# A change to a kernel

A Trainium2 kernel in raw Bass for eight cores. Each change is traced through the code before it is run; then its result is given, and at the end why.

## The inputs

From the reference program:

~~~python
D_MODEL = 1024
BATCH = 16
SEQ = 2048
DEPTH = 1
MEM_LEN = 256
D_S5 = D_MODEL // 2
D_LRU = D_MODEL - D_S5
S5_GROUP = 16
S5_GROUPS = D_S5 // S5_GROUP
S5_STATE = 64
LRU_HEADS = 8
LRU_HEAD_DIM = D_LRU // LRU_HEADS
CONV_WIDTH = 4
LRU_C = 8.0
D_FF = 4 * D_MODEL
CA_HEADS = 4
CA_HEAD_DIM = D_MODEL // CA_HEADS
D_IN = D_S5 + 2 * D_LRU
ALPHA = (2 * DEPTH) ** 0.25
BETA = (8 * DEPTH) ** -0.25
LN_EPS = 1e-5
RMS_EPS = 1e-6
def setup_inputs(seed: int = 0) -> dict:
    key = jax.random.key(seed)
    ks = iter(jax.random.split(key, 48))
    nrm = lambda shape, s: s * jax.random.normal(next(ks), shape, jnp.float32)
    L = DEPTH
    x = jax.random.normal(next(ks), (BATCH, SEQ, D_MODEL), jnp.float32)
    mem = jax.random.normal(next(ks), (BATCH, MEM_LEN, D_MODEL), jnp.float32)
    n = jnp.arange(S5_STATE, dtype=jnp.float32)
    s5_a_re = -0.5 + nrm((L, S5_GROUPS, S5_STATE), 0.01)
    s5_a_im = jnp.pi * n + nrm((L, S5_GROUPS, S5_STATE), 0.01)
    s5_log_dt = jax.random.uniform(next(ks), (L, S5_GROUPS), jnp.float32,
                                   math.log(1e-3), math.log(1e-1))
    u_a = jax.random.uniform(next(ks), (L, D_LRU), jnp.float32, 0.9, 0.999)
    a0 = u_a ** (1.0 / LRU_C)
    lru_lambda = jnp.log(a0) - jnp.log1p(-a0)
    return {
        "x": x,
        "mem": mem,
        "ln_in_g": 1.0 + nrm((D_MODEL,), 0.02),
        "ln_in_b": nrm((D_MODEL,), 0.02),
        "w_in": nrm((L, D_MODEL, D_IN), D_MODEL ** -0.5),
        "s5_a_re": s5_a_re,
        "s5_a_im": s5_a_im,
        "s5_log_dt": s5_log_dt,
        "s5_b_re": nrm((L, S5_GROUPS, S5_STATE, S5_GROUP), (2.0 * S5_GROUP) ** -0.5),
        "s5_b_im": nrm((L, S5_GROUPS, S5_STATE, S5_GROUP), (2.0 * S5_GROUP) ** -0.5),
        "s5_c_re": nrm((L, S5_GROUPS, S5_GROUP, S5_STATE), (2.0 * S5_STATE) ** -0.5),
        "s5_c_im": nrm((L, S5_GROUPS, S5_GROUP, S5_STATE), (2.0 * S5_STATE) ** -0.5),
        "s5_d": nrm((L, S5_GROUPS, S5_GROUP), 1.0),
        "s5_w_glu": nrm((L, D_S5, D_S5), D_S5 ** -0.5),
        "s5_b_glu": nrm((L, D_S5), 0.02),
        "conv_w": nrm((L, CONV_WIDTH, D_LRU), CONV_WIDTH ** -0.5),
        "conv_b": nrm((L, D_LRU), 0.02),
        "lru_w_a": nrm((L, LRU_HEADS, LRU_HEAD_DIM, LRU_HEAD_DIM), LRU_HEAD_DIM ** -0.5),
        "lru_b_a": nrm((L, LRU_HEADS, LRU_HEAD_DIM), 0.02),
        "lru_w_x": nrm((L, LRU_HEADS, LRU_HEAD_DIM, LRU_HEAD_DIM), LRU_HEAD_DIM ** -0.5),
        "lru_b_x": nrm((L, LRU_HEADS, LRU_HEAD_DIM), 0.02),
        "lru_lambda": lru_lambda,
        "g_s5": 1.0 + nrm((L, D_S5), 0.02),
        "g_lru": 1.0 + nrm((L, D_LRU), 0.02),
        "w_mix_out": nrm((L, D_MODEL, D_MODEL), BETA * D_MODEL ** -0.5),
        "ln1_g": 1.0 + nrm((L, D_MODEL), 0.02),
        "ln1_b": nrm((L, D_MODEL), 0.02),
        "mem_ln_g": 1.0 + nrm((L, D_MODEL), 0.02),
        "mem_ln_b": nrm((L, D_MODEL), 0.02),
        "w_q": nrm((L, D_MODEL, D_MODEL), D_MODEL ** -0.5),
        "w_k": nrm((L, D_MODEL, D_MODEL), D_MODEL ** -0.5),
        "w_v": nrm((L, D_MODEL, D_MODEL), BETA * D_MODEL ** -0.5),
        "w_o": nrm((L, D_MODEL, D_MODEL), BETA * D_MODEL ** -0.5),
        "ln2_g": 1.0 + nrm((L, D_MODEL), 0.02),
        "ln2_b": nrm((L, D_MODEL), 0.02),
        "w_ff1": nrm((L, D_MODEL, D_FF), BETA * D_MODEL ** -0.5),
        "w_ff2": nrm((L, D_FF, D_MODEL), BETA * D_FF ** -0.5),
        "ln3_g": 1.0 + nrm((L, D_MODEL), 0.02),
        "ln3_b": nrm((L, D_MODEL), 0.02),
    }
~~~

## The kernel

This version passes the check below. Parts that the changes do not touch are left out, as marked.

~~~python
import math
import numpy as np
import concourse.bass as bass
import concourse.mybir as mybir
from concourse.bass_utils import run_bass_kernel_spmd
F32 = mybir.dt.float32
BF16 = mybir.dt.bfloat16
AF = mybir.ActivationFunctionType
ALU = mybir.AluOpType
NCORES = 8
D = 1024
SEQ = 2048
NTOK = 4096
# ... lines 14 to 16 left out
LN_EPS = 1e-5
RMS_EPS = 1e-6
NT = 512
NCH = NTOK // NT
PI = math.pi
VC = {}
# ... lines 23 to 65 left out
class Count:
# ... lines 67 to 69 left out
    def mark(self, ins):
        self.value += 1
        ins.then_inc(self.sem, 1)
        return self.sem, self.value
# ... lines 74 to 81 left out
def build_program():
    nc = bass.Bass("TRN2", target_bir_lowering=False)
    PE, ACT, DVE, POOL, SP = nc.tensor, nc.scalar, nc.vector, nc.gpsimd, nc.sync
    S = Sems(nc)
# ... lines 86 to 98 left out
    for name, n in [("in", 3), ("k", 2), ("v", 2), ("glu", 1), ("mix", 2), ("q", 2), ("o", 2), ("ff1a", 4), ("ff2a", 4),
                    ("ff1b", 4), ("ff2b", 4)]:
        cols = 2048 if name == "glu" else 4096
        W32[name] = din("w_" + name, [n, 128, cols])
        WBF[name] = nc.dram_tensor("bf_" + name, [n, 128, cols], BF16).ap()
    outT = nc.dram_tensor("outT", [D, NTOK], F32, kind="ExternalOutput").ap()
    xT_v = xT.rearrange("(kt p) n -> p kt n", p=128)
    memT_v = memT.rearrange("(kt p) n -> p kt n", p=128)
    outT_v = outT.rearrange("(kt p) n -> p kt n", p=128)
# ... lines 108 to 111 left out
    bank = [nc.alloc_psum_tensor(f"bank{i}", [128, 512], F32) for i in range(8)]
    ar = Arena(nc, nc.sbuf_base + 31 - (nc.sbuf_base + 31) % 32)
    vecs = ar.new("vecs", [128, NV], F32)
    ones_ln = ar.new("ones_ln", [128, 128], BF16)
# ... lines 116 to 147 left out
    VV = ar.new("VV", [128, 2, D], BF16)
    at_r = ar.at
    R = [ar.new(f"R{i}", [128, 8, NT], F32) for i in range(2)]
    ba = ar.new("ba", [128, 8, NT], BF16)
    bb = ar.new("bb", [128, 8, NT], BF16)
    E = ar.new("E", [128, 4, NT], BF16)
    at_xm = ar.at
    x_mean = ar.new("x_mean", [128, NT], F32)
    x_t = ar.new("x_t", [128, NT], F32)
    h2b = ar.new("h2b", [128, 8, NT], BF16)
    ffb = ar.new("ffb", [128, 16, NT], BF16)
# ... lines 159 to 162 left out
    y_mean = ar.new("y_mean", [128, NT], F32)
    y_t = ar.new("y_t", [128, NT], F32)
# ... lines 165 to 167 left out
    yxb = ar.new("yxb", [128, 4, NT], BF16)
    ar.at = at_xm
    P = [ar.new(f"P{i}", [128, 4, MEM], BF16) for i in range(2)]
    ar.at = at_ysq
    ysq = ar.new("ysq", [128, 8, NT], BF16)
# ... lines 173 to 182 left out
    NX = [(xt, n_xb, UG, hb)] + [(R[1], xb1, sq1, hb1)] + [(xt, n_xb, UG, hb)] * (NCH - 2)
    U = UG[:, 0:4]
# ... lines 185 to 249 left out
    def vc(name, i):
        c = VC[name] + i
        return vecs[:, c:c + 1]
    def periods(f, x, y, z, each):
        live = {"f": f, "x": (step for n in range(NCH) for step in x(n)),
                "y": (step for n in range(NCH) for step in y(n)), "z": (step for n in range(NCH) for step in z(n))}
        for s in FIRST + [s for s in SCHED if s != "z"] + 5 * SCHED + LAST:
            assert next(live[s], "end") != "end", s
            each()
        for s in "fxyz":
            assert next(live[s], "end") == "end", s
    def mixers(f):
        return (step for n in range(1, NCH) for step in f(n))
    def prologue(f, ahead):
        for i, _ in enumerate(f(0)):
            yield i + 1
            if i + 1 in AHEAD:
# ... lines 267 to 272 stand in the diff
    BX = Banks(bank[3:6])
    BY = Banks(bank[0:3])
    def claim(banks, key, sem, value):
        i = banks.n % len(banks.banks)
        banks.n += 1
        if banks.free[i] is not None:
            PE.wait_ge(*banks.free[i])
        banks.free[i] = (S[sem], value)
        banks.table[key] = banks.banks[i]
        return banks.banks[i]
# ... lines 283 to 287 left out
    def landing(kind):
        which = ("cast" if kind == "cast" else "ring") + str(len(landed) % 4)
        loads[which] = loads.get(which, 0) + 1
        landed.append((S[which], 16 * loads[which]))
    def ring_take(name, k, sem, value):
        n = len(tiles)
        if name in ("b", "c"):
            tiles.append(((sc_b if name == "b" else sc_c)[k], name, None, (S[sem], value)))
        elif name in ("k", "v"):
            tiles.append((W32[name][k], "cast", None, (S[sem], value)))
        elif (name, k) in kept:
            tiles.append((WBF[name][k], kept[name, k], None, (S[sem], value)))
        else:
            kept[name, k] = n
            tiles.append((W32[name][k], "cast", WBF[name][k], (S[sem], value)))
        landing(tiles[n][1])
        PE.wait_ge(*landed[n])
# ... lines 305 to 318 stand in the diff
        for step in prologue(pe_f, ahead):
            if step == 13:
                pe_setup_in()
                pe_setup_lags()
            elif step == 18:
                pe_setup_shifts()
            elif step == 25:
                bm = claim(BX, "mm", "m_mean", 2)
                bq = claim(BX, "mq", "m_var", 1)
                stats("m_", 0, bm, bq, m_xb, 1, m_sq, 2)
            elif 34 <= step < 50:
# ... lines 330 to 332 left out
    def pe_setup_in():
        PE.wait_ge(S["d_ident"], 16)
        PE.wait_ge(S["su_G"], 4)
        for q in range(16):
            b = claim(BY, ("T", q), "su_T", q + 1)
            for half in range(2):
                for ri in range(2):
                    c0 = 256 * half + 128 * ri
                    ins = PE.transpose(b[:, c0:c0 + 128], Gall[:, ri, q, half].rearrange("p a b -> p (a b)"), ident[:])
            ins.then_inc(S["su_tr"], 1)
    def pe_setup_lags():
        PE.wait_ge(S["su_F0"], 1)
        for i in range(2):
            b = claim(BY, ("Z", i), "su_zd", i + 1)
            for q8 in range(8):
                q = 8 * i + q8
                for half in range(2):
                    c0 = 64 * q8 + 32 * half
                    for ri in range(2):
                        ins = PE.matmul(b[:, c0:c0 + 32], Gall[:, ri, q, half].rearrange("p a b -> p (a b)"),
                                        F0[:, ri, q, :], start=ri == 0, stop=ri == 1)
            ins.then_inc(S["su_zp"], 1)
    def pe_setup_shifts():
        PE.wait_ge(S["consts"], 3)
        PE.wait_ge(S["su_zd"], 2)
        for j in range(4):
            for i in range(3):
                b = claim(BY, ("W", j, i), "su_w", 3 * j + i + 1)
                for to in range(4):
                    up = (96, 96, 128)[i] - 32 * to
                    ins = PE.matmul(b[:].rearrange("p (q s) -> p q s", q=4)[:, :, 32 * to:32 * to + 32], wide[:, up:up + 128],
                                    Zs[:, 4 * j:4 * j + 4, (1, 0, 0)[i], :], start=True, stop=True)
                ins.then_inc(S["su_wp"], 1)
    kv_w = [None]
    def pe_memory(g):
# ... lines 368 to 372 left out
        for kt in range(8):
            if g < 8:
                w = kv_w[0][:].rearrange("p (g kt c) -> p g kt c", g=4, kt=8)
                ins = PE.matmul(b[:], w[:, g % 4, kt, :], memb[:, kt, :], start=kt == 0, stop=kt == 7)
            else:
                w = kv_w[0][:].rearrange("p (kt c) -> p kt c", kt=8)
                ins = PE.matmul(b[:], memb[:, kt, g % 4 * 128:g % 4 * 128 + 128], w[:, kt, :], start=kt == 0, stop=kt == 7)
        ins.then_inc(S["kv_mm"], 1)
    def pe_linear(banks, key, name, rhs, mm, ev, n0):
        for m in range(W32[name].shape[0] * 4):
# ... lines 383 to 385 left out
            for kt in range(8):
                ins = PE.matmul(b[:], w[:, m % 4, kt, :], rhs(kt), start=kt == 0, stop=kt == 7)
# ... lines 388 to 390 left out
    def pe_states_in(n, j, w):
        b = claim(BF, ("B", n, j), "st_ab", 4 * n + j + 1)
        for kq in range(4):
            for ri in range(2):
                for half in range(2):
                    c0 = 256 * ri + 64 * kq
                    ins = PE.matmul(b[:, c0:c0 + 64], w[:, 4 * (j % 2) + kq, half, ri, :],
                                    U4[:, j, kq, 64 * half:64 * half + 64], start=half == 0, stop=half == 1)
        ins.then_inc(S["st_ps"], 1)
    def pe_states_out(n, j):
# ... lines 401 to 412 left out
        for kq in range(4):
            for half in range(2):
# ... lines 415 to 418 left out
                for ri in range(2):
                    ins = PE.matmul(o, wf[:, kq, half, ri, :], Hprev[:, j, ri, kq, :], start=False, stop=ri == 1)
# ... lines 421 to 426 left out
    def pe_glu(n, w, m0):
        for m in (m0, m0 + 1):
            b = claim(BF, ("g", n, m), "sg", 4 * n + m + 1)
            for kt in range(4):
                ins = PE.matmul(b[:], w[:, kt, m * 128:(m + 1) * 128], U[:, kt, :], start=kt == 0, stop=kt == 3)
# ... lines 432 to 439 left out
    def pe_rms(f, n, sq4):
        b = claim(BF, (f, n), f + "var", n + 1)
        PE.wait_ge(S[f + "sq"], n + 1)
        for t in range(4):
            ins = PE.matmul(b[:], ones_rms[:], sq4[:, t, :], start=t == 0, stop=t == 3)
        ins.then_inc(S[f + "ps"], 1)
    def pe_f(n):
        x, xb, sq, h = NX[n]
# ... lines 448 to 451 left out
        bm = claim(norm_banks(n), ("nm", n), "n_mean", 2 * (n + 1))
        bq = claim(norm_banks(n), ("nq", n), "n_var", n + 1)
        stats("n_", n, bm, bq, xb, n + 1, sq, 2 * (n + 1))
        yield
        for _ in range(4):
# ... lines 457 to 493 left out
        for _ in range(4):
# ... lines 495 to 515 left out
    def pe_scores(n, hd):
        PE.wait_ge(S["q_ev"], 8 * n + 2 * hd + 2)
        for i in range(2):
            b = claim(BX, ("s", n, hd, i), "ex", 16 * n + 4 * hd + 2 * i + 2)
            for tb in (2 * i, 2 * i + 1):
                for kk in range(2):
                    ins = PE.matmul(b[:, 256 * (tb % 2):256 * (tb % 2) + 256], bb[:, 2 * hd + kk, tb * 128:(tb + 1) * 128],
                                    KT[:, 2 * hd + kk, :], start=kk == 0, stop=kk == 1)
            ins.then_inc(S["sc"], 1)
    def pe_probs(n, hd):
# ... lines 526 to 528 left out
        for mt in range(2):
            b = claim(BX, ("t", n, hd, mt), "pt", 8 * n + 2 * hd + mt + 1)
            for tb in range(4):
                ins = PE.matmul(b[:, tb * 128:(tb + 1) * 128], P[hd % 2][:, tb, mt * 128:(mt + 1) * 128], ident_b[:],
                                start=True, stop=True)
            ins.then_inc(S["tr"], 1)
    def pe_x_stats(k):
        bm = claim(BX, ("xm", k), "x_mean", 2 * k + 2)
        bq = claim(BX, ("xq", k), "x_var", k + 1)
        stats("x_", k, bm, bq, E, 4 * (k + 1), bb, 4 * (k + 1))
    def pe_x(n):
# ... lines 540 to 542 left out
        yield from pe_linear(BX, ("mix", n), "mix", lambda kt: YS5[:, kt, :] if kt < 4 else YLRU[:, kt - 4, :], "mix_mm",
# ... lines 544 to 546 left out
        for _ in range(4):
            yield
        PE.wait_ge(S["x_aff"], 16 * n + 8)
        yield from pe_linear(BX, ("q", n), "q", lambda kt: ba[:, kt, :], "q_mm", "q_ev", 8 * n)
# ... lines 551 to 553 left out
        for hd in range(4):
# ... lines 555 to 559 left out
            for dt in range(2):
                b = claim(BX, ("av", n, hd, dt), "attn", 8 * n + 2 * hd + dt + 1)
                for mt in range(2):
                    ins = PE.matmul(b[:], VV[:, mt, (2 * hd + dt) * 128:(2 * hd + dt + 1) * 128], E[:, 2 * (hd % 2) + mt, :],
                                    start=mt == 0, stop=mt == 1)
                ins.then_inc(S["av"], 1)
            yield
        PE.wait_ge(S["attn"], 8 * (n + 1))
        yield from pe_linear(BX, ("o", n), "o", lambda kt: ba[:, kt, :], "o_mm", "o_ev", 8 * n)
        pe_x_stats(2 * n + 1)
        yield
        for _ in range(4):
            yield
    def pe_y(n):
        for hf in range(2):
            if hf == 0:
# ... lines 576 to 581 stand in the diff
                    w = ring_take("ff2" + "ab"[hf], m // 2, "ff2_mm", u + 2)[:].rearrange("p (g kt c) -> p g kt c", g=2, kt=16)
                if m == 0:
                    PE.wait_ge(S["ffb"], 32 * n + 16 * (hf + 1))
                b = claim(BY, ("f2", n, hf, m), "ff2_ev", u + 1)
                for kt in range(16):
                    ins = PE.matmul(b[:], w[:, m % 2, kt, :], ffb[:, kt, :], start=kt == 0, stop=kt == 15)
                ins.then_inc(S["ff2_mm"], 1)
                yield
        bm = claim(BY, ("ym", n), "y_mean", 2 * (n + 1))
# ... lines 591 to 596 stand in the diff
    at = {}
    dve_own = Count(S["dve_own"])
    act_own = Count(S["act_own"])
    def dve_program():
        _k = [0]
# ... lines 602 to 605 left out
        DVE.memset(ones_ln[:], 1.0 / 1024.0)
# ... lines 607 to 619 left out
        ts(ang[:, 1], ang[:, 0], PI / 2, ALU.add)
        c(DVE.tensor_copy(red, ang))
        for k in range(6):
            ts(tmp2, ang, (2 * k + 1) * PI, ALU.is_gt, -2.0 * PI, ALU.mult)
            tt(red, red, tmp2, ALU.add)
        at["n_red"] = nn[0]
        ahead = mixers(dve_f)
        for step in prologue(dve_f, ahead):
# ... lines 628 to 637 left out
            elif step == 23:
                DVE.wait_ge(S["d_memt"], 16)
                DVE.tensor_tensor(out=m_xb[:], in0=memt[:, 0:8:2, :], in1=memt[:, 1:8:2, :], op=ALU.add).then_inc(S["m_xb"], 1)
# ... lines 641 to 647 left out
    def c(ins):
        ins.then_inc(S["su"], 1)
# ... lines 650 to 652 left out
        c(DVE.tensor_tensor(out=out, in0=a, in1=b, op=op))
# ... lines 654 to 659 left out
        DVE.tensor_tensor(out=ta, in0=xr, in1=yr, op=ALU.mult)
        tt(tb, xi, yi, ALU.mult)
        tt(dr, ta, tb, ALU.subtract)
        DVE.tensor_tensor(out=ta, in0=xr, in1=yi, op=ALU.mult)
# ... lines 664 to 669 left out
    def dve_setup_powers():
# ... lines 671 to 692 left out
        c(DVE.reciprocal(out=den, in_=den))
# ... lines 694 to 707 left out
        DVE.tensor_scalar(out=halves[:, 0, :], in0=vecs[:, VC["b_a"]:VC["b_a"] + 4], scalar1=0.5, scalar2=None, op0=ALU.mult)
        DVE.tensor_scalar(out=halves[:, 1, :], in0=vecs[:, VC["b_x"]:VC["b_x"] + 4], scalar1=0.5, scalar2=None, op0=ALU.mult)
        DVE.tensor_scalar(out=halves[:, 2, :], in0=vecs[:, VC["b_glu"]:VC["b_glu"] + 4], scalar1=0.5, scalar2=None,
                          op0=ALU.mult).then_inc(S["consts"], 1)
        DVE.wait_ge(S["su_act"], 6)
        DVE.tensor_scalar(out=halves[:, 3, :], in0=halves[:, 3, :], scalar1=1.0, scalar2=None, op0=ALU.add).then_inc(S["su_cn"], 1)
    def dve_setup_lags():
# ... lines 715 to 717 left out
        DVE.tensor_tensor(out=T1[:], in0=br, in1=xr, op=ALU.mult)
        tt(T2[:], bi, xi, ALU.mult)
        DVE.tensor_tensor(out=T1[:], in0=T1[:], in1=T2[:], op=ALU.subtract).then_inc(S["su_g"], 1)
        DVE.tensor_tensor(out=T3[:], in0=br, in1=xi, op=ALU.mult)
        DVE.wait_ge(S["su_g"], 2)
        tt(T2[:], bi, xr, ALU.mult)
        DVE.tensor_tensor(out=T3[:], in0=T3[:], in1=T2[:], op=ALU.add).then_inc(S["su_g"], 1)
    def dve_setup_out():
# ... lines 726 to 728 left out
        DVE.tensor_scalar(out=halves[:, 3, :], in0=halves[:, 3, :], scalar1=-4.0, scalar2=None, op0=ALU.mult).then_inc(S["su_cn"], 1)
# ... lines 730 to 733 left out
        DVE.tensor_tensor(out=T1[:], in0=cr, in1=xr, op=ALU.mult)
        tt(T2[:], ci, xi, ALU.mult)
        DVE.tensor_tensor(out=T1[:], in0=T1[:], in1=T2[:], op=ALU.add).then_inc(S["su_g"], 1)
        DVE.wait_ge(S["su_G"], 4)
        DVE.tensor_tensor(out=T3[:], in0=ci, in1=xr, op=ALU.mult)
        DVE.wait_ge(S["su_g"], 4)
        tt(T2[:], cr, xi, ALU.mult)
        DVE.tensor_tensor(out=T3[:], in0=T3[:], in1=T2[:], op=ALU.subtract).then_inc(S["su_g"], 1)
    def dve_setup_tables():
# ... lines 743 to 746 left out
        for k in range(6):
            L = 1 << k
            ta, tb = (v[:, i * 512:i * 512 + 16 * L].rearrange("p (q i) -> p q i", i=L) for i in range(2))
            yr, yi = (w[:, :, L - 1:L].to_broadcast([128, 16, L]) for w in (COS, SIN))
            cmul(COS[:, :, L:2 * L], SIN[:, :, L:2 * L], COS[:, :, 0:L], SIN[:, :, 0:L], yr, yi, ta, tb)
        d4 = vecs[96:128, VC["s5_d"]:VC["s5_d"] + 16].unsqueeze(2).to_broadcast([32, 16, 32])
        i4 = ident[96:128, 96:128].unsqueeze(1).to_broadcast([32, 16, 32])
# ... lines 754 to 756 left out
        DVE.tensor_copy(ident_b[:], ident[:]).then_inc(S["consts"], 1)
        tt(DD[96:128], i4, d4, ALU.mult)
    def dve_setup_diagonal():
        for i in range(2):
            DVE.wait_ge(S["su_Z"], i + 1)
# ... lines 762 to 780 stand in the diff
        q = 4 * n + t
        cw = VC["conv_w"] + 4 * t
        DVE.wait_ge(S["l_xc"], q + 1)
        for k in range(3):
            if k:
                DVE.wait_ge(S["l_cv"], 3 * q + k)
            DVE.scalar_tensor_tensor(out=xc[:, t, :], in0=XL[:, t, 1 + k:1 + k + NT], scalar=vecs[:, cw + k:cw + k + 1],
                                     in1=xc[:, t, :], op0=ALU.mult, op1=ALU.add).then_inc(S["l_cv"], 1)
# ... lines 789 to 792 left out
    def dve_states(n, j):
        u = 4 * n + j
        sv = BF["B", n, j][:].rearrange("p (r c) -> p r c", r=2)
        cb = COS[:, 4 * j:4 * j + 4, :].rearrange("p q c -> p (q c)").unsqueeze(1).to_broadcast([128, 2, 256])
        sb = SIN[:, 4 * j:4 * j + 4, :].rearrange("p q c -> p (q c)").unsqueeze(1).to_broadcast([128, 2, 256])
# ... lines 798 to 801 left out
        DVE.tensor_tensor(out=a2, in0=sv, in1=cb, op=ALU.mult)
        DVE.tensor_tensor(out=b2, in0=sv, in1=sb, op=ALU.mult).then_inc(S["st_ab"], 1)
        DVE.wait_ge(S["st_ab"], u + 1)
        DVE.tensor_tensor(out=r2[:, 0, :], in0=a2[:, 0, :], in1=b2[:, 1, :], op=ALU.add)
        DVE.tensor_tensor(out=r2[:, 1, :], in0=a2[:, 1, :], in1=b2[:, 0, :], op=ALU.subtract).then_inc(S["st_r"], 1)
        yield
        DVE.wait_ge(S["st_r"], u + 1)
        for ri in range(2):
            for k in range(4):
                q = 4 * j + k
                DVE.tensor_tensor_scan(out=R_[:, ri, k, :], data0=RHO[:, q:q + 1].to_broadcast([128, 64]), data1=R_[:, ri, k, :],
                                       initial=Hl[:, ri, q:q + 1] if n % 4 else 0.0, op0=ALU.mult,
                                       op1=ALU.add).then_inc(S["st_q"], 1)
# ... lines 815 to 824 left out
        DVE.tensor_tensor(out=a2, in0=r2, in1=cb, op=ALU.mult)
        DVE.tensor_tensor(out=b2, in0=r2, in1=sb, op=ALU.mult).then_inc(S["st_ab2"], 1)
        DVE.wait_ge(S["st_ab2"], u + 1)
        DVE.wait_ge(S["st_h0"], u + 1)
        DVE.tensor_tensor(out=Hprev[:, j, 0, :, 1:64], in0=A_[:, 0, :, 0:63], in1=B_[:, 1, :, 0:63], op=ALU.subtract)
        DVE.tensor_tensor(out=Hprev[:, j, 1, :, 1:64], in0=A_[:, 1, :, 0:63], in1=B_[:, 0, :, 0:63],
                          op=ALU.add).then_inc(S["st_h"], 1)
        DVE.tensor_tensor(out=Hl[:, 0, 4 * j:4 * j + 4], in0=A_[:, 0, :, 63], in1=B_[:, 1, :, 63], op=ALU.subtract)
        DVE.tensor_tensor(out=Hl[:, 1, 4 * j:4 * j + 4], in0=A_[:, 1, :, 63], in1=B_[:, 0, :, 63],
                          op=ALU.add).then_inc(S["st_hl"], 1)
# ... lines 835 to 839 left out
        DVE.scalar_tensor_tensor(out=mu[t % 2][:], in0=aa[t % 2][:], scalar=-1.0, in1=aa[t % 2][:], op0=ALU.mult,
                                 op1=ALU.mult).then_inc(S["l_m1"], 1)
        DVE.wait_ge(S["l_i"], q + 1)
        DVE.scalar_tensor_tensor(out=ig[t % 2][:], in0=ig[t % 2][:], scalar=1.0, in1=xc[:, t, :], op0=ALU.add,
                                 op1=ALU.mult).then_inc(S["l_g1"], 1)
        DVE.wait_ge(S["l_m1"], q + 1)
        DVE.tensor_scalar(out=mu[t % 2][:], in0=mu[t % 2][:], scalar1=1.0, scalar2=1e-18, op0=ALU.add,
                          op1=ALU.max).then_inc(S["l_m2"], 1)
# ... lines 848 to 852 left out
        DVE.tensor_tensor(out=i_[:], in0=i_[:], in1=m_[:], op=ALU.mult).then_inc(S["l_g2"], 1)
# ... lines 854 to 856 left out
        DVE.tensor_tensor_scan(out=m_[:], data0=a_[:], data1=i_[:], initial=hlast[:, t:t + 1] if n % 4 else 0.0,
                               op0=ALU.mult, op1=ALU.add).then_inc(S["l_h"], 1)
        DVE.wait_ge(S["l_h"], q + 1)
        DVE.tensor_tensor(out=l_y32[:, t, :], in0=m_[:], in1=GG[:, t, :], op=ALU.mult).then_inc(S["r_y"], 1)
# ... lines 861 to 868 left out
    def dve_f(n):
        x, xb, sq, h = NX[n]
# ... lines 871 to 876 left out
        DVE.tensor_tensor(out=xb[:, 0:2], in0=x[:, 0:4:2, :], in1=x[:, 1:4:2, :], op=ALU.add)
# ... lines 878 to 880 left out
        DVE.tensor_tensor(out=xb[:, 2:4], in0=x[:, 4:8:2, :], in1=x[:, 5:8:2, :], op=ALU.add).then_inc(S["n_xb"], 1)
# ... lines 882 to 886 left out
        for _ in range(7):
# ... lines 888 to 921 left out
        DVE.tensor_scalar(out=g_rs[:], in0=BF["g_", n][:], scalar1=4.0 * RMS_EPS, scalar2=None, op0=ALU.add).then_inc(S["g_var"], 1)
# ... lines 923 to 943 left out
        DVE.tensor_scalar(out=l_rs[:], in0=BF["r_", n][:], scalar1=RMS_EPS, scalar2=None, op0=ALU.add).then_inc(S["r_var"], 1)
# ... lines 945 to 951 left out
    def dve_residual(n, key, mm, ev, h):
        r = R[n % 2]
        for m in range(8):
            DVE.wait_ge(S[mm], 8 * n + m + 1)
            DVE.wait_ge(S[h], 8 * n + m + 1)
            DVE.scalar_tensor_tensor(out=r[:, m, :], in0=r[:, m, :], scalar=ALPHA, in1=BX[key, n, m][:], op0=ALU.mult,
                                     op1=ALU.add).then_inc(S[ev], 1)
            if m % 2:
                DVE.wait_ge(S[ev], 8 * n + m + 1)
                DVE.tensor_tensor(out=E[:, m // 2, :], in0=r[:, m - 1, :], in1=r[:, m, :], op=ALU.add).then_inc(S["x_xb"], 1)
# ... lines 962 to 969 left out
    def dve_weights(n, hd):
        DVE.wait_ge(S["ex"], 16 * n + 4 * hd + 4)
        DVE.wait_ge(*dve_own.mark(DVE.reciprocal(out=s_rec[:, hd % 2, :], in_=s_sum[:, hd % 2, :])))
# ... lines 973 to 975 left out
    def dve_x(n):
# ... lines 977 to 982 left out
        yield from dve_residual(n, "mix", "mix_mm", "mix_ev", "h0")
# ... lines 984 to 986 left out
        yield from dve_norm("x_", 2 * n, BX["xq", 2 * n], r, x_mean, x_t)
        for _ in range(4):
# ... lines 989 to 1000 left out
        yield from dve_residual(n, "o", "o_mm", "o_ev", "h1")
# ... lines 1002 to 1004 left out
        yield from dve_norm("x_", 2 * n + 1, BX["xq", 2 * n + 1], r, x_mean, x_t)
    def dve_y(n):
        r = R[n % 2]
        for hf in range(2):
            for m in range(16):
                u = 32 * n + 16 * hf + m
                DVE.wait_ge(S["relu"], u + 1)
                if m == 0 and (n or hf):
                    DVE.wait_ge(S["ff2_mm"], 16 * n + 8 * hf)
# ... lines 1014 to 1019 stand in the diff
                DVE.wait_ge(S["ff2_mm"], u + 1)
                if hf == 0:
                    DVE.wait_ge(S["h2"], 8 * n + m + 1)
                    DVE.scalar_tensor_tensor(out=r[:, m, :], in0=r[:, m, :], scalar=ALPHA, in1=b[:], op0=ALU.mult,
                                             op1=ALU.add).then_inc(S["ff2_ev"], 1)
                else:
                    DVE.wait_ge(S["ff2_ev"], 16 * n + m + 1)
                    DVE.tensor_tensor(out=r[:, m, :], in0=r[:, m, :], in1=b[:], op=ALU.add).then_inc(S["ff2_ev"], 1)
                    if m % 2:
                        DVE.wait_ge(S["ff2_ev"], u + 1)
                        if m == 1:
                            DVE.wait_ge(S["ffb"], 32 * (n + 1))
                        DVE.tensor_tensor(out=yxb[:, m // 2, :], in0=r[:, m - 1, :], in1=r[:, m, :],
# ... lines 1033 to 1042 stand in the diff
        cn = halves[:, 3, :]
        ACT.wait_ge(S["d_sl"], 16)
        ACT.activation(at["dt"], sl[:, 2, :], AF.Exp).then_inc(S["su_act"], 1)
        ACT.wait_ge(S["su"], at["n_are"])
        ACT.activation(at["mag"], at["are"], AF.Exp).then_inc(S["su_act"], 1)
        ACT.activation(RHO[:], at["are"], AF.Exp, scale=8.0).then_inc(S["su_act"], 1)
        ACT.activation(at["irho"], at["are"], AF.Exp, scale=-8.0).then_inc(S["su_act"], 1)
# ... lines 1050 to 1054 left out
        ACT.activation(cn, lamv, AF.Exp, scale=-1.0).then_inc(S["su_act"], 1)
        ahead = mixers(act_f)
        for step in prologue(act_f, ahead):
            if step == 2:
                act_zero(W4F[:].rearrange("p q h r s -> p (q h r s)"), 8192)
            elif step == 3:
                act_setup_powers()
            elif step == 7:
                ACT.wait_ge(S["su_cn"], 1)
                ACT.activation(cn, cn, AF.Ln).then_inc(S["su_act"], 1)
            elif step == 9:
                act_setup_lags(0)
            elif step == 11:
                act_setup_lags(1)
            elif step == 13:
                for q in range(16):
                    ACT.wait_ge(S["su_tr"], q + 1)
                    ACT.activation(W4B[:, q].rearrange("p a b c -> p (a b c)"), BY["T", q][:], AF.Copy).then_inc(S["su_T"], 1)
            elif step == 14:
                act_setup_out()
            elif step == 16:
                for i in range(2):
                    ACT.wait_ge(S["su_zp"], i + 1)
                    ACT.activation(Zs[:, 8 * i:8 * i + 8].rearrange("p a b c -> p (a b c)"), BY["Z", i][:],
                                   AF.Copy).then_inc(S["su_Z"], 1)
            elif step == 18:
                for j in range(4):
                    for i in range(3):
                        ACT.wait_ge(S["su_wp"], 3 * j + i + 1)
                        ACT.activation(W4K[:, 4 * j:4 * j + 4, i, :], BY["W", j, i][:].rearrange("p (q s) -> p q s", q=4),
                                       AF.Copy).then_inc(S["su_w"], 1)
            elif step == 23:
# ... lines 1087 to 1089 left out
                for h in range(2):
                    ACT.activation(m_sq[:, 4 * h:4 * h + 4, :], memt[:, 4 * h:4 * h + 4, :], AF.Square).then_inc(S["m_sq"], 1)
# ... lines 1092 to 1095 left out
            elif step == 31:
                ACT.wait_ge(S["c_ps"], 4)
                ACT.wait_ge(S["d_scc"], 128)
                act_affine("m_", 0, 0, memb, memt, "mem_g", "mem_b")
            elif step == 33:
                act_affine("m_", 0, 1, memb, memt, "mem_g", "mem_b")
            elif step >= 35:
                act_memory(step - 35)
        periods(ahead, act_x, act_y, act_z, lambda: None)
    def act_zero(out, n):
        ACT.activation(out, zero[:].to_broadcast([128, n]), AF.Copy).then_inc(S["su_z"], 1)
    def act_setup_powers():
        ACT.wait_ge(S["su_g"], 1)
        for h in range(2):
            for tl in range(4):
                ACT.activation(LA[:, :, :, 4 * h + tl], LP[:, :, :, 7 - 2 * tl - h], AF.Copy).then_inc(S["su_act"], 1)
    def act_setup_lags(ri):
        ACT.wait_ge(S["su_z"], 1)
        ACT.wait_ge(S["su_g"], ri + 2)
        for g in range(2):
            rows = slice(64 * g, 64 * g + 64)
            ACT.activation(Gall[rows, ri].rearrange("p q h t c -> p (q h t) c")[:, :, 16 * g:16 * g + 16],
                           (T1, T3)[ri][rows].rearrange("p q t c -> p (q t) c"), AF.Copy).then_inc(S["su_G"], 1)
    def act_setup_out():
        ACT.wait_ge(S["su_z"], 2)
        for ri, t in ((0, T1), (1, T3)):
            ACT.wait_ge(S["su_g"], ri + 4)
            for g in range(2):
                rows = slice(64 * g, 64 * g + 64)
                ACT.activation(W4F[rows, :, :, ri, :].rearrange("p q h (t c) -> p (q h) t c", t=4)[:, :, :, 16 * g:16 * g + 16],
                               t[rows].rearrange("p q (h t) c -> p (q h) t c", h=2), AF.Copy).then_inc(S["su_G"], 1)
    def act_memory(g):
        ACT.wait_ge(S["kv_mm"], g + 1)
        if g < 8:
            ACT.activation(KTm[:, :, g, :], BX["kv", g][:].rearrange("p (s c) -> p s c", s=2), AF.Copy).then_inc(S["kv_ev"], 1)
# ... lines 1131 to 1151 stand in the diff
            ACT.activation(xc[:, t, :], XL[:, t, 4:4 + NT], AF.Identity, bias=vc("conv_b", t),
                           scale=vecs[:, VC["conv_w"] + 4 * t + 3:VC["conv_w"] + 4 * t + 4]).then_inc(S["l_xc"], 1)
    def act_gates(n, k):
        if n == 0 and k == 0:
            ACT.wait_ge(S["su_cn"], 2)
        for t in (2 * k, 2 * k + 1):
# ... lines 1158 to 1163 left out
            ACT.activation(aa[t % 2][:], BF["lr", n, t][:], AF.Tanh, bias=halves[:, 0, t:t + 1], scale=0.5).then_inc(S["l_r"], 1)
            ACT.wait_ge(S["l_pi"], q + 1)
            ACT.activation(ig[t % 2][:], BF["li", n, t][:], AF.Tanh, bias=halves[:, 1, t:t + 1], scale=0.5).then_inc(S["l_i"], 1)
    def act_decay(n, k):
        for t in (2 * k, 2 * k + 1):
            ACT.wait_ge(S["l_r"], 4 * n + t + 1)
            ACT.activation(aa[t % 2][:], aa[t % 2][:], AF.Exp, bias=halves[:, 3, t:t + 1],
                           scale=halves[:, 3, t:t + 1]).then_inc(S["l_a"], 1)
    def act_factor(n, k):
        for t in (2 * k, 2 * k + 1):
            ACT.wait_ge(S["l_m2"], 4 * n + t + 1)
            ACT.activation(mu[t % 2][:], mu[t % 2][:], AF.Ln, scale=0.25).then_inc(S["l_ml"], 1)
        for t in (2 * k, 2 * k + 1):
            ACT.wait_ge(S["l_ml"], 4 * n + t + 1)
            ACT.activation(mu[t % 2][:], mu[t % 2][:], AF.Exp, scale=0.5).then_inc(S["l_mu"], 1)
    def act_glu(n, m0):
        for m in (m0, m0 + 1):
# ... lines 1181 to 1187 left out
            ACT.activation(sg[m % 2][:], BF["g", n, m][:], AF.Tanh, bias=halves[:, 2, m:m + 1], scale=0.5).then_inc(S["sg"], 1)
    def act_rms_square(f, n, y, sq4):
        ACT.wait_ge(S[f + "y"], 4 * (n + 1))
        ACT.activation(sq4, y[:], AF.Square).then_inc(S[f + "sq"], 1)
# ... lines 1192 to 1194 left out
    def act_f(n):
        x, xb, sq, hn = NX[n]
# ... lines 1197 to 1199 left out
        for h in range(2):
# ... lines 1201 to 1204 left out
            ACT.activation(sq[:, 4 * h:4 * h + 4, :], x[:, 4 * h:4 * h + 4, :], AF.Square).then_inc(S["n_sq"], 1)
# ... lines 1206 to 1243 left out
        for _ in range(10):
# ... lines 1245 to 1302 left out
    def act_exp(n, hd):
        if hd >= 2:
            ACT.wait_ge(S["tr"], 8 * n + 2 * hd - 2)
        for tb in range(4):
            ACT.wait_ge(S["mx"], 8 * n + 2 * hd + tb // 2 + 1)
            ACT.activation(P[hd % 2][:, tb, :], BX["s", n, hd, tb // 2][:, 256 * (tb % 2):256 * (tb % 2) + 256], AF.Exp,
                           bias=s_max[:, hd % 2, tb:tb + 1], accum_out=s_sum[:, hd % 2, tb:tb + 1]).then_inc(S["ex"], 1)
    def act_x(n):
# ... lines 1311 to 1317 left out
        for m in range(8):
            ACT.wait_ge(S["q_mm"], 8 * n + m + 1)
            ACT.activation(bb[:, m, :], BX["q", n, m][:], AF.Copy, scale=0.0625).then_inc(S["q_ev"], 1)
# ... lines 1321 to 1324 left out
        for hd in range(4):
            for mt in range(2):
# ... lines 1327 to 1330 left out
                ACT.activation(E[:, 2 * (hd % 2) + mt, :], BX["t", n, hd, mt][:], AF.Copy).then_inc(S["pt"], 1)
# ... lines 1332 to 1334 left out
            for dt in range(2):
                ACT.wait_ge(S["av"], 8 * n + 2 * hd + dt + 1)
                ACT.activation(ba[:, 2 * hd + dt, :], BX["av", n, hd, dt][:], AF.Copy).then_inc(S["attn"], 1)
            yield
        yield from act_square_pairs(n, "o_ev")
        if n:
            ACT.wait_ge(S["ff1_mm"], 32 * n)
        yield from act_x_norm(n, 2 * n + 1, h2b, "ln2_g", "ln2_b")
    def act_y(n):
        r = R[n % 2]
        for hf in range(2):
            for m in range(16):
                u = 32 * n + 16 * hf + m
                ACT.wait_ge(S["ff1_mm"], u + 1)
                if m == 0 and hf == 0 and n:
                    ACT.wait_ge(S["y_pm"], n)
                if u > 1:
                    ACT.wait_ge(S["ffb"], u - 1)
# ... lines 1353 to 1358 stand in the diff
                        ACT.wait_ge(S["y_nrm"], 2 * n)
                    ACT.wait_ge(S["ff2_ev"], 16 * n + 8 + m + 1)
                    ACT.activation(ysq[:, m - 1:m + 1, :], r[:, m - 1:m + 1, :], AF.Square).then_inc(S["y_sq"], 1)
# ... lines 1362 to 1369 stand in the diff
        yield
        yield
        act_affine("y_", n, 1, r, r, "ln3_g", "ln3_b")
        yield
        yield
# ... lines 1375 to 1391 left out
    def pool_program():
        def first(n):
# ... lines 1394 to 1398 left out
        for n in range(4):
            first(n)
# ... lines 1401 to 1412 left out
        for _ in range(9):
# ... lines 1414 to 1421 left out
        for _ in range(21):
# ... lines 1423 to 1428 left out
        for _ in range(20):
# ... lines 1430 to 1432 left out
        for kt in range(8):
# ... lines 1434 to 1443 left out
        for _ in range(10):
            yield
        pool_affine(n, "x_aff", 16 * n, "ln1_g", "ln1_b", "h1")
        for _ in range(21):
# ... lines 1448 to 1451 left out
        for _ in range(33):
            yield
    def pool_z(n):
        for _ in range(5):
# ... lines 1456 to 1478 left out
    def sp_program():
        SP.dma_start(out=sl[:], in_=s5sl_d).then_inc(S["d_sl"], 16)
        SP.dma_start(out=bsl[:], in_=bsl_d).then_inc(S["d_bsl"], 16)
        SP.dma_start(out=vecs[:], in_=vecs_d).then_inc(S["d_vecs"], 16)
        SP.dma_start(out=csl[:], in_=csl_d).then_inc(S["d_csl"], 16)
        sp_input(0, 0)
        sp_input(0, 1)
        SP.dma_start(out=ident[:], in_=ident_d).then_inc(S["d_ident"], 16)
        SP.dma_start(out=F0[:], in_=cpad_d).then_inc(S["d_cpad"], 16)
        fills["sp"] = 4
        ahead = mixers(sp_f)
        for step in prologue(sp_f, ahead):
# ... lines 1491 to 1494 left out
            elif step == 16:
                SP.wait_ge(S["su_zp"], 2)
                SP.dma_start(out=R[1][:], in_=xT_v[:, :, NT:2 * NT]).then_inc(S["d_x1"], 16)
            elif step == 17:
                sp_setup_lags()
            elif step == 36:
                SP.wait_ge(S["m_aff"], 8)
                sp_reload(0)
            elif step == 50:
                SP.wait_ge(S["kv_ev"], 16)
                for s in range(2):
                    SP.dma_start(out=sc_kv[s][:, 0:2048], in_=KTm[:, s].rearrange("p a b -> p (a b)")).then_inc(S["d_kvs"], 16)
                    SP.dma_start(out=sc_kv[s][:, 2048:4096], in_=VVm[:, s].rearrange("p a b -> p (a b)")).then_inc(S["d_kvs"], 16)
                SP.wait_ge(S["d_kvs"], 64)
                SP.wait_ge(S["d_scb"], 32)
# ... lines 1510 to 1517 stand in the diff
        for j in range(4):
            SP.dma_start(out=sc_c[j][:, 0:2048],
                         in_=W4F[:, 4 * j:4 * j + 4].rearrange("p a b c d -> p (a b c d)")).then_inc(S["d_scc"], 16)
            SP.dma_start(out=sc_c[j][:, 2048:3584],
                         in_=W4K[:, 4 * j:4 * j + 4].rearrange("p a b c -> p (a b c)")).then_inc(S["d_scc"], 16)
    def sp_input(n, h):
        SP.dma_start(out=xt[:, 4 * h:4 * h + 4, :], in_=xT_v[:, 4 * h:4 * h + 4, n * NT:(n + 1) * NT]).then_inc(S[f"d_xt{h}"], 16)
    def sp_f(n):
        for _ in range(7):
# ... lines 1527 to 1530 left out
        for _ in range(37):
            yield
        if 1 < n + 1 < NCH:
            SP.wait_ge(S["l_g1"], 4 * (n + 1))
            sp_input(n + 1, 0)
        for _ in range(5):
            yield
        if 1 < n + 1 < NCH:
# ... lines 1539 to 1541 left out
    def sp_reload(n):
        SP.wait_ge(S["d_zs"], zs(n))
        for h in range(2):
            if n >= 2:
                SP.wait_ge(S[f"d_out{h}"], 16 * (n - 1))
            SP.dma_start(out=R[n % 2][:, 4 * h:4 * h + 4, :].rearrange("p a b -> p (a b)"),
                         in_=sc_z[n % 2][:, 2048 * h:2048 * h + 2048]).then_inc(S[f"d_zl{h}"], 16)
    def sp_x(n):
# ... lines 1550 to 1552 left out
            else:
                SP.wait_ge(S["in_mm"], 24)
            SP.dma_start(out=KT[:].rearrange("p a b -> p (a b)"), in_=sc_kv[n // 4][:, 0:2048]).then_inc(S["d_kv"], 16)
            SP.dma_start(out=VV[:].rearrange("p a b -> p (a b)"), in_=sc_kv[n // 4][:, 2048:4096]).then_inc(S["d_kv"], 16)
        if n > 1:
            sp_reload(n)
# ... lines 1559 to 1579 stand in the diff
    for n, tile in enumerate(tiles):
        row = list(kept_before[-1])
        row[n % 4] += tile[1] == "cast" and tile[2] is not None
        kept_before.append(row)
    dve_program()
    act_program()
# ... lines 1586 to 1671 left out
~~~

## The check

Each version is built for the chip and then run in the instruction-level simulator with its race detector on. The run must end, and the outputs must be finite and agree with the reference within bounds. A version can fail by a data race, a semaphore race, a deadlock, NaN or inf, wrong values, a read of memory that it has not written, or a refusal by the build. The simulator fills memory that was never written with NaN and refuses most reads of bytes that still belong to an earlier tile.

## Change 1, to the kernel above

~~~diff
--- before.py
+++ after.py
@@ -267,6 +267,8 @@
                 next(ahead)
     def zs(n):
         return 16 * (n + 1 if n < 1 else n)
+    def y_halves(i):
+        return i // 4, i % 4, slice(i // 4 * NT // 2, (i // 4 + 1) * NT // 2)
     def norm_banks(n):
         return BX if n == 1 else BF
     BF = Banks(bank[6:8])
@@ -305,14 +307,15 @@
         return ring[n % 4]
     def pe_used():
         used.append(len(tiles))
-    def stats(f, k, bm, bq, xb, nxb, sq, nsq):
+    def stats(f, k, bm, bq, xb, nxb, sq, nsq, cols=slice(0, NT)):
+        w = cols.stop - cols.start
         PE.wait_ge(S[f + "xb"], nxb)
         for i in range(4):
-            ins = PE.matmul(bm[:], ones_ln[:], xb[:, i, :], start=i == 0, stop=i == 3)
+            ins = PE.matmul(bm[:, 0:w], ones_ln[:], xb[:, i, cols], start=i == 0, stop=i == 3)
         ins.then_inc(S[f + "pm"], 1)
         PE.wait_ge(S[f + "sq"], nsq)
         for i in range(8):
-            ins = PE.matmul(bq[:], ones_ln[:], sq[:, i, :], start=i == 0, stop=i == 7)
+            ins = PE.matmul(bq[:, 0:w], ones_ln[:], sq[:, i, cols], start=i == 0, stop=i == 7)
         ins.then_inc(S[f + "pq"], 1)
     def pe_program():
         ahead = mixers(pe_f)
@@ -576,6 +579,9 @@
                 PE.wait_ge(S["x_aff"], 16 * n + 16)
             yield from pe_linear(BY, ("f1", n, hf), "ff1" + "ab"[hf], lambda kt: h2b[:, kt, :], "ff1_mm", "relu",
                                  32 * n + 16 * hf)
+            if hf == 1 and n == NCH - 1:
+                yield from pe_y_last()
+                return
             for m in range(8):
                 u = 16 * n + 8 * hf + m
                 if m % 2 == 0:
@@ -591,6 +597,29 @@
         bq = claim(BY, ("yq", n), "y_var", n + 1)
         stats("y_", n, bm, bq, yxb, 4 * (n + 1), ysq, 4 * (n + 1))
         yield
+    def pe_y_last():
+        n = NCH - 1
+        PE.wait_ge(S["ffb"], 32 * n + 32)
+        ws = []
+        for i in range(8):
+            th, p, cols = y_halves(i)
+            if i == 5:
+                pe_y_stats(0)
+            if th == 0:
+                ws.append(ring_take("ff2b", p, "ff2_mm", 16 * n + 16 + 2 * p + 2)[:].rearrange("p (g kt c) -> p g kt c", g=2, kt=16))
+            for m in (2 * p, 2 * p + 1):
+                b = claim(BY, ("f2", n, 1, m, th), "ff2_ev", 16 * n + 8 + 8 * th + m + 1)
+                for kt in range(16):
+                    ins = PE.matmul(b[:, 0:NT // 2], ws[p][:, m % 2, kt, :], ffb[:, kt, cols], start=kt == 0, stop=kt == 15)
+                ins.then_inc(S["ff2_mm"], 1)
+            yield
+        pe_y_stats(1)
+        yield
+    def pe_y_stats(th):
+        k = NCH - 1 + th
+        bm = claim(BY, ("ym", k), "y_mean", 2 * (k + 1))
+        bq = claim(BY, ("yq", k), "y_var", k + 1)
+        stats("y_", k, bm, bq, yxb, 4 * (k + 1), ysq, 4 * (k + 1), y_halves(4 * th)[2])
     def pe_z(n):
         for _ in range(5):
             yield
@@ -762,19 +791,20 @@
             zb = BY["Z", i][96:128, :].rearrange("p (q h c) -> p q h c", q=8, h=2)
             DVE.tensor_tensor(out=Zs[96:128, 8 * i:8 * i + 8, 1, :], in0=zb[:, :, 1, :], in1=DD[96:128, 8 * i:8 * i + 8, :],
                               op=ALU.add).then_inc(S["su_zd"], 1)
-    def dve_norm(f, k, bq, r, mean, t):
+    def dve_norm(f, k, bq, r, mean, t, cols=slice(0, NT)):
         DVE.wait_ge(S[f + "mean"], 2 * k + 2)
         DVE.wait_ge(S[f + "pq"], k + 1)
-        DVE.scalar_tensor_tensor(out=t[:], in0=bq[:], scalar=LN_EPS, in1=t[:], op0=ALU.add,
+        w = cols.stop - cols.start
+        DVE.scalar_tensor_tensor(out=t[:, cols], in0=bq[:, 0:w], scalar=LN_EPS, in1=t[:, cols], op0=ALU.add,
                                  op1=ALU.subtract).then_inc(S[f + "var"], 1)
         for h in range(2):
-            rh = r[:, 4 * h:4 * h + 4, :]
-            centred = dve_own.mark(DVE.tensor_tensor(out=rh, in0=rh, in1=mean[:].unsqueeze(1).to_broadcast([128, 4, NT]),
+            rh = r[:, 4 * h:4 * h + 4, cols]
+            centred = dve_own.mark(DVE.tensor_tensor(out=rh, in0=rh, in1=mean[:, cols].unsqueeze(1).to_broadcast([128, 4, w]),
                                                      op=ALU.subtract))
             yield
             DVE.wait_ge(S[f + "rstd"], k + 1)
             DVE.wait_ge(*centred)
-            DVE.tensor_tensor(out=rh, in0=rh, in1=t[:].unsqueeze(1).to_broadcast([128, 4, NT]),
+            DVE.tensor_tensor(out=rh, in0=rh, in1=t[:, cols].unsqueeze(1).to_broadcast([128, 4, w]),
                               op=ALU.mult).then_inc(S[f + "nrm"], 1)
             yield
     def dve_conv(n, t):
@@ -1014,6 +1044,9 @@
                 DVE.tensor_tensor(out=ffb[:, m, :], in0=rl[m % 2][:], in1=rl[m % 2][:], op=ALU.mult).then_inc(S["ffb"], 1)
                 if m % 2:
                     yield
+            if hf == 1 and n == NCH - 1:
+                yield from dve_y_last()
+                return
             for m in range(8):
                 u = 16 * n + 8 * hf + m
                 b = BY["f2", n, hf, m]
@@ -1033,10 +1066,43 @@
                                           op=ALU.add).then_inc(S["y_xb"], 1)
                 yield
         yield
+    def dve_y_last():
+        n = NCH - 1
+        r = R[n % 2]
+        norm = None
+        for i in range(8):
+            th, p, cols = y_halves(i)
+            if i > 5:
+                next(norm)
+            for m in (2 * p, 2 * p + 1):
+                u = 16 * n + 8 + 8 * th + m
+                DVE.wait_ge(S["ff2_mm"], u + 1)
+                DVE.wait_ge(S["ff2_ev"], 16 * n + m + 1)
+                DVE.tensor_tensor(out=r[:, m, cols], in0=r[:, m, cols], in1=BY["f2", n, 1, m, th][:, 0:NT // 2],
+                                  op=ALU.add).then_inc(S["ff2_ev"], 1)
+            DVE.wait_ge(S["ff2_ev"], u + 1)
+            if i == 0:
+                DVE.wait_ge(S["ffb"], 32 * (n + 1))
+            DVE.tensor_tensor(out=yxb[:, p, cols], in0=r[:, 2 * p, cols], in1=r[:, 2 * p + 1, cols],
+                              op=ALU.add).then_inc(S["y_xb"], 1)
+            if i == 5:
+                norm = dve_y_norm(0)
+                next(norm)
+            yield
+        next(norm)
+        yield
+    def dve_y_norm(th):
+        k = NCH - 1 + th
+        DVE.wait_ge(S["y_sq"], 4 * (k + 1))
+        DVE.wait_ge(S["y_xb"], 4 * (k + 1))
+        return dve_norm("y_", k, BY["yq", k], R[(NCH - 1) % 2], x_mean, x_t, y_halves(4 * th)[2])
     def dve_z(n):
-        DVE.wait_ge(S["y_sq"], 4 * (n + 1))
-        DVE.wait_ge(S["y_xb"], 4 * (n + 1))
-        yield from dve_norm("y_", n, BY["yq", n], R[n % 2], y_mean, y_t)
+        if n == NCH - 1:
+            yield from dve_y_norm(1)
+        else:
+            DVE.wait_ge(S["y_sq"], 4 * (n + 1))
+            DVE.wait_ge(S["y_xb"], 4 * (n + 1))
+            yield from dve_norm("y_", n, BY["yq", n], R[n % 2], y_mean, y_t)
         yield
     def act_program():
         lamv = vecs[:, VC["lam"]:VC["lam"] + 4]
@@ -1131,21 +1197,22 @@
         else:
             hc, t = divmod(g - 8, 4)
             ACT.activation(VVm[:, t // 2, t % 2, hc * 512:hc * 512 + 512], BX["kv", g][:], AF.Copy).then_inc(S["kv_ev"], 1)
-    def act_mean(f, k, bm, mean, t):
+    def act_mean(f, k, bm, mean, t, cols=slice(0, NT)):
         ACT.wait_ge(S[f + "pm"], k + 1)
         if mean is y_mean:
             ACT.wait_ge(S["y_pq"], k + 1)
-        ACT.activation(mean[:], bm[:], AF.Copy).then_inc(S[f + "mean"], 1)
+        w = cols.stop - cols.start
+        ACT.activation(mean[:, cols], bm[:, 0:w], AF.Copy).then_inc(S[f + "mean"], 1)
         ACT.wait_ge(S[f + "pq"], k + 1)
-        ACT.activation(t[:], bm[:], AF.Square).then_inc(S[f + "mean"], 1)
-    def act_rstd(f, k, t):
+        ACT.activation(t[:, cols], bm[:, 0:w], AF.Square).then_inc(S[f + "mean"], 1)
+    def act_rstd(f, k, t, cols=slice(0, NT)):
         ACT.wait_ge(S[f + "var"], k + 1)
-        ACT.wait_ge(*act_own.mark(ACT.activation(t[:], t[:], AF.Ln)))
-        ACT.activation(t[:], t[:], AF.Exp, scale=-0.5).then_inc(S[f + "rstd"], 1)
-    def act_affine(f, k, h, dst, r, gname, bname):
+        ACT.wait_ge(*act_own.mark(ACT.activation(t[:, cols], t[:, cols], AF.Ln)))
+        ACT.activation(t[:, cols], t[:, cols], AF.Exp, scale=-0.5).then_inc(S[f + "rstd"], 1)
+    def act_affine(f, k, h, dst, r, gname, bname, cols=slice(0, NT)):
         ACT.wait_ge(S[f + "nrm"], 2 * k + h + 1)
         for kt in range(4 * h, 4 * h + 4):
-            ACT.activation(dst[:, kt, :], r[:, kt, :], AF.Identity, bias=vc(bname, kt),
+            ACT.activation(dst[:, kt, cols], r[:, kt, cols], AF.Identity, bias=vc(bname, kt),
                            scale=vc(gname, kt)).then_inc(S[f + "aff"], 1)
     def act_taps(n, k):
         for t in (2 * k, 2 * k + 1):
@@ -1353,6 +1420,9 @@
                 ACT.activation(rl[m % 2][:], BY["f1", n, hf, m][:], AF.Relu).then_inc(S["relu"], 1)
                 if m % 2:
                     yield
+            if hf == 1 and n == NCH - 1:
+                yield from act_y_last()
+                return
             for m in range(8):
                 if hf == 1 and m % 2:
                     if m == 1 and n:
@@ -1362,8 +1432,36 @@
                 yield
         act_mean("y_", n, BY["ym", n], y_mean, y_t)
         yield
+    def act_y_last():
+        n = NCH - 1
+        r = R[n % 2]
+        ACT.wait_ge(S["y_nrm"], 2 * n)
+        first = y_halves(0)[2]
+        for i in range(8):
+            th, p, cols = y_halves(i)
+            if i == 5:
+                act_mean("y_", n, BY["ym", n], x_mean, x_t, first)
+            elif i == 6:
+                act_rstd("y_", n, x_t, first)
+            ACT.wait_ge(S["ff2_ev"], 16 * n + 8 + 8 * th + 2 * p + 2)
+            ACT.activation(ysq[:, 2 * p:2 * p + 2, cols], r[:, 2 * p:2 * p + 2, cols], AF.Square).then_inc(S["y_sq"], 1)
+            if i == 7:
+                act_affine("y_", n, 0, r, r, "ln3_g", "ln3_b", first)
+            yield
+        act_mean("y_", n + 1, BY["ym", n + 1], x_mean, x_t, y_halves(4)[2])
+        act_affine("y_", n, 1, r, r, "ln3_g", "ln3_b", first)
+        yield
     def act_z(n):
         r = R[n % 2]
+        if n == NCH - 1:
+            second = y_halves(4)[2]
+            act_rstd("y_", n + 1, x_t, second)
+            yield
+            for h in range(2):
+                act_affine("y_", n + 1, h, r, r, "ln3_g", "ln3_b", second)
+                yield
+                yield
+            return
         act_rstd("y_", n, y_t)
         yield
         act_affine("y_", n, 0, r, r, "ln3_g", "ln3_b")
@@ -1510,8 +1608,8 @@
                 SP.wait_ge(S["d_scc"], 128)
             sp_top_up()
         periods(ahead, sp_x, sp_y, sp_z, sp_top_up)
-        SP.wait_ge(S["d_out0"], 16 * NCH)
-        SP.wait_ge(S["d_out1"], 16 * NCH)
+        SP.wait_ge(S["d_out0"], 16 * (NCH + 1))
+        SP.wait_ge(S["d_out1"], 16 * (NCH + 1))
     def sp_setup_lags():
         SP.wait_ge(S["su_G"], 8)
         SP.wait_ge(S["su_w"], 12)
@@ -1559,21 +1657,24 @@
         for _ in range(32):
             yield
     def sp_y(n):
-        for _ in range(33):
-            yield
-    def sp_out(n, h):
-        SP.wait_ge(S["y_aff"], 8 * n + 4 * h + 4)
+        for _ in range(32):
+            yield
         if n == NCH - 1:
-            SP.wait_ge(S[f"d_out{h}"], 16 * n)
-        SP.dma_start(out=outT_v[:, 4 * h:4 * h + 4, n * NT:(n + 1) * NT],
-                     in_=R[n % 2][:, 4 * h:4 * h + 4, :]).then_inc(S[f"d_out{h}"], 16)
+            sp_out(n, 0, n, y_halves(0)[2])
+            sp_out(n, 1, n, y_halves(0)[2])
+        yield
+    def sp_out(n, h, k, cols):
+        SP.wait_ge(S["y_aff"], 8 * k + 4 * h + 4)
+        SP.dma_start(out=outT_v[:, 4 * h:4 * h + 4, n * NT + cols.start:n * NT + cols.stop],
+                     in_=R[n % 2][:, 4 * h:4 * h + 4, cols]).then_inc(S[f"d_out{h}"], 16)
     def sp_z(n):
-        yield
-        yield
-        sp_out(n, 0)
-        yield
-        yield
-        sp_out(n, 1)
+        k, cols = (n + 1, y_halves(4)[2]) if n == NCH - 1 else (n, slice(0, NT))
+        yield
+        yield
+        sp_out(n, 0, k, cols)
+        yield
+        yield
+        sp_out(n, 1, k, cols)
         yield
     pe_program()
     kept_before = [[0, 0, 0, 0]]
~~~

### Trace

1. Hunks in order.
 - `y_halves(i)`: new helper that returns a token half, a pair index and a column slice.
 - `stats`: gains `cols` and uses widths `0:w` of banks `bm`, `bq`.
 - `pe_y`: for n = 7, hf = 1 it hands over to `pe_y_last`; `pe_y_stats(th)` uses k = 7 and 8. Touched: BY banks, ring slots, `ff2_mm`, `ff2_ev`.
 - `dve_norm`: gains `cols`.
 - `dve_y`, `dve_y_last`, `dve_y_norm`, `dve_z`: R[1], yxb, x_mean, x_t.
 - `act_mean`, `act_rstd`, `act_affine`: gain `cols`.
 - `act_y_last`, `act_z`: ysq, x_mean, x_t, R[1], `y_aff`.
 - SP: final waits become 16*9; `sp_y` issues two stores; `sp_out` loses the wait on `d_out`.

2. Slices. `i // 4 * NT // 2` is 0 for i = 0..3 and 512 // 2 = 256 for i = 4..7; the stops are 256 and 512. So the slices are 0:256 and 256:512 and w = 256. The default slice gives w = 512, so every other caller of `stats`, `dve_norm`, `act_mean`, `act_rstd` and `act_affine` is unchanged. A 256-column fp32 output fits in one bank and all starts are element aligned. Closed.

3. Step counts, since `periods` asserts that each generator ends exactly. The old tail after ff1 was 8 yields plus 1 on DVE, PE and ACT. `pe_y_last` yields 8 + 1, `dve_y_last` 8 + 1, `act_y_last` 8 + 1. `sp_y` yields 32 + 1 = 33. `dve_z` for n = 7 is 4 from `dve_norm` plus 1; `act_z` is 1 + 2*2 = 5; `sp_z` is still 5. The inner `norm` generator has four yields and gets four `next` calls: i = 5, 6, 7 and after the loop. None raises StopIteration. Closed.

4. `ff2_mm` and `ff2_ev` values. Before the tail both are 16*7 + 8 = 120. `pe_y_last` adds 16 groups: th 0, m 0..7 give 121..128; th 1 gives 129..136. DVE waits `u + 1` with u = 120 + 8*th + m: first 121, middle (th 1, m 0) 129, last 136. The claims use `16 * n + 8 + 8 * th + m + 1`, the same numbers. The accumulate into `r[:, m, cols]` waits `ff2_ev >= 113 + m`, the hf 0 write of that m. The pair sum waits `ff2_ev >= u + 1`, which covers both members. Closed.

5. Weight ring. `ring_take` runs only for th 0, and `ws[p]` is read again in th 1. Is the slot released too early? The release value is `16*n + 16 + 2*p + 2`: p = 0 gives 130, which is th 1, m = 1, the last reader; p = 3 gives 136, the last group. Four tiles are held in `ring[n % 4]`, and these are the last four tiles taken in the y stream. The slots they need come from the ff1b tiles, all issued earlier on PE, so holding four cannot block. The loads in `sp_top_up` are left out, but its inputs are still the tiles and the per-step counts.

6. The per-chunk counters. `y_sq` and `y_xb` stand at 28 before the tail. th 0 brings both to 32, th 1 to 36, matching 4*(k+1) for k = 7, 8. `y_mean` goes 14, 16, 18; `y_var` 7, 8, 9; `y_nrm` 14, 16, 18; `y_aff` 56, 64, 72. Each has one incrementing engine among the printed lines, and ScalarE and VectorE queues are strict FIFO by the Trainium skill's PSUM page, so 32 on `y_sq` is the last th 0 square. Closed.

7. Deadlock over the three BY banks. Let th 0, m 7 sit in bank a, and th 1, m 0 and m 1 in b and c. At i = 5 `ym` takes a (waits ff2_ev 128) and `yq` takes b (129). Then m 2 takes c (130), and m 3 takes a and waits `y_mean >= 16`. ACT at i = 5 runs `act_mean` first; it needs `y_pm`, `y_pq` >= 8, already issued by PE. So m 3 proceeds.
 At i = 6, m 4 takes b and waits `y_var >= 8`. DVE at i = 5 evicts m 2, m 3, then runs the first part of `norm`, which needs `y_mean` 16 and `y_pq` 8. It does not need m 4.
 ACT at i = 5 then waits ff2_ev 132, which DVE issues before the norm. At i = 6 ACT runs `act_rstd` (y_var 8) before waiting 134; DVE at i = 6 first waits `y_rstd` 8. No cycle.

8. End of the tail. ACT at i = 7 squares after ff2_ev 136, so `y_sq` is 36, then waits `y_nrm >= 15`, issued by DVE at i = 6. PE `pe_y_stats(1)` takes c (m 5) and a (m 6) and waits 36 and 36. ACT then runs `act_mean` for k = 8 (y_pm 9, y_pq 9) and waits `y_nrm` 16, issued by the last `next(norm)`, which needs only `y_rstd` 8. `act_z` waits `y_var` 9 from `dve_y_norm(1)`. Closed.

9. Moved scratch: why x_mean and x_t? `act_mean` holds y_mean back until `y_pq`, consistent with y_mean sharing bytes with ysq; ysq's second half is being written here, so y_mean would be unsafe. x_mean and x_t share bytes with P0 and P1 (2 KiB each). Could x(7) still read them? ff1 of n = 7 waits `x_aff >= 16n + 16`, whose affine needs the normalised r, after DVE's last read of x_mean and x_t. ff1, relu, ffb, ff2, `y_xb` and `y_pm` then chain to ACT's first write. P's readers are earlier still. The order of LAST is left out, but y(7) consumes x(7)'s h2b. Skipping the `y_pq` wait before the first Copy only lets ACT read `bm` while PE writes `bq`, a different bank. Closed.

10. Concurrent halves. PE reads yxb and ysq columns 0:256 while DVE and ACT write 256:512. DVE normalises `r[..., 0:256]` while ACT squares 256:512. The stores read 0:256 while ACT later rewrites 256:512. All byte ranges are disjoint. The in-place centring of th 0 is held by `y_sq >= 32`, so ACT's squares have read r. In x_t, ACT's Square, DVE's subtract, Ln/Exp and DVE's multiply are linked by `y_mean`, `y_var`, `act_own` and `y_rstd`.

11. The older-tile guards. `ACT.wait_ge(S["y_nrm"], 2 * n)` moves to the tail's start, one step earlier than m = 1; z(6) on DVE supplies 14 and needs nothing from this tail. The position of z(6) is left out with LAST, yet y(7)'s early BY claims already need `y_var` 7. `ffb >= 256` is still waited before the first yxb write.

12. Removed `d_out` wait. Outs 0..6 give 112 in all, and two more stores per semaphore bring the total to 144 = 16*9. Stores of n = 6 and both halves may be in flight together on one semaphore. The skill's DMA page warns that a partial threshold can then be met by a later DMA's engines. Which waits follow? Only the final 144, the full total, which no subset can meet. `sp_reload(7)` waits 96 earlier in SP order than these stores. The same shape stands in `d_kvs` (four stores, waited for only at the full 64). The stores touch disjoint columns of outT. Closed.

13. Forecast. No fault was found. The riskiest new access is ACT writing x_mean and x_t before the second half is done, closed by `x_aff` reaching 16n + 16 ahead of ff1; next is the shared `d_out`, closed by its full-total wait. Left over is LAST, which is not printed. The forecast is a pass.

Verdict before the run: it passes the check (chance of passing: 83 in 100).

### Result

The version passed the check.

## Why change 1 passed

A near version failed with a data race:

~~~text
RaceCondition: Single-core race (core 0)
READ(y_mean_47_89) without proper synchronization with prior op WRITE(ysq_52_94) which is Activation instruction #1552, but this READ is only synchronized with Activation instructions through #1551.
Prior Instruction I-19380 : ACT Activation out=[dt.bfloat16@ysq_52_94_set+2304:[[4096, 128], [512, 2], [1, 256]]] in=[dt.float32@R1_36_78_set+2304:[[4096, 128], [512, 2], [1, 256]], 0, 1, 0] func=ActivationFunctionType.Square  update:S[y_sq]++1
[cut]
~~~

From that version to this one:

~~~diff
--- before.py
+++ after.py
@@ -1096,5 +1096,5 @@
         DVE.wait_ge(S["y_sq"], 4 * (k + 1))
         DVE.wait_ge(S["y_xb"], 4 * (k + 1))
-        return dve_norm("y_", k, BY["yq", k], R[(NCH - 1) % 2], y_mean, y_t, y_halves(4 * th)[2])
+        return dve_norm("y_", k, BY["yq", k], R[(NCH - 1) % 2], x_mean, x_t, y_halves(4 * th)[2])
     def dve_z(n):
         if n == NCH - 1:
@@ -1441,7 +1441,7 @@
             th, p, cols = y_halves(i)
             if i == 5:
-                act_mean("y_", n, BY["ym", n], y_mean, y_t, first)
+                act_mean("y_", n, BY["ym", n], x_mean, x_t, first)
             elif i == 6:
-                act_rstd("y_", n, y_t, first)
+                act_rstd("y_", n, x_t, first)
             ACT.wait_ge(S["ff2_ev"], 16 * n + 8 + 8 * th + 2 * p + 2)
             ACT.activation(ysq[:, 2 * p:2 * p + 2, cols], r[:, 2 * p:2 * p + 2, cols], AF.Square).then_inc(S["y_sq"], 1)
@@ -1449,5 +1449,5 @@
                 act_affine("y_", n, 0, r, r, "ln3_g", "ln3_b", first)
             yield
-        act_mean("y_", n + 1, BY["ym", n + 1], y_mean, y_t, y_halves(4)[2])
+        act_mean("y_", n + 1, BY["ym", n + 1], x_mean, x_t, y_halves(4)[2])
         act_affine("y_", n, 1, r, r, "ln3_g", "ln3_b", first)
         yield
@@ -1456,5 +1456,5 @@
         if n == NCH - 1:
             second = y_halves(4)[2]
-            act_rstd("y_", n + 1, y_t, second)
+            act_rstd("y_", n + 1, x_t, second)
             yield
             for h in range(2):
@@ -1666,6 +1666,4 @@
     def sp_out(n, h, k, cols):
         SP.wait_ge(S["y_aff"], 8 * k + 4 * h + 4)
-        if k >= NCH - 1:
-            SP.wait_ge(S[f"d_out{h}"], 16 * k)
         SP.dma_start(out=outT_v[:, 4 * h:4 * h + 4, n * NT + cols.start:n * NT + cols.stop],
                      in_=R[n % 2][:, 4 * h:4 * h + 4, cols]).then_inc(S[f"d_out{h}"], 16)
~~~

The easiest place to break is the scratch for the mean and rstd of the early token half. `ysq` is placed with `ar.at = at_ysq`, and the near version's message shows a READ of `y_mean` racing with ACT's Square write into `ysq`, so the two share bytes. In the old flow that was safe: every square of a chunk came before the statistics, and `if mean is y_mean:` made ACT wait for `y_pq`, when PE has finished reading `ysq`.

In `act_y_last` the two uses overlap. `act_mean` for the first half runs at i == 5, while squares of the second half still follow at i = 5, 6 and 7. The near version put the mean in `y_mean`, so DVE's read of it in `dve_norm` (the centring subtract for h = 1, at i = 7) met the Square of i = 6, `out=...ysq_52_94_set+2304`, that its waits did not cover: its last wait on ACT was for `y_rstd`, which ACT raises just before that Square.

This version passes `x_mean, x_t` in `act_y_last` and `dve_y_norm`, and `x_t` in `act_z`. Those lie from `at_xm`, shared with `P`, and the last use of either in x(7) precedes the affine that PE awaits with `PE.wait_ge(S["x_aff"], 16 * n + 16)`. That chain reaches ACT's first write through ff1, ff2, `y_xb` and `y_pm`. The near version's `d_out` wait is also gone here; the final `16 * (NCH + 1)` is a full total.

The trace in hindsight. The forecast was right. Step 9 decided it: it inferred the sharing of `y_mean` and `ysq` from the `y_pq` wait and closed x_mean through `x_aff`. The near version's message confirms that sharing.

Step 11's "one step earlier than m = 1" holds: the old loop yielded once at m = 0 before it reached the wait under `if m == 1 and n:`, while the new wait runs before the tail's first yield.

Recounted and true: `ff2_mm` 120 to 136, ring releases 130 to 136, `y_aff` 56, 64, 72, `d_out` 144.

Steps 5, 9, 11 and 13 touched on the unprinted `sp_top_up` and `LAST`. The pass settles those doubts for the simulator, and that the dropped `d_out` wait raises no semaphore race there. A chip was not run.

To carry over. When a tail is split so that statistics of one part run while another part is still being squared, check whether the mean and rstd scratch shares bytes with the square buffer, and trace the last reader of whatever bytes replace it.
